# Start-up of the first mixer: input and weight loads, PE warm-up matmuls, norm gain in PSUM, RoPE tables, and index projections in a fixed engine order

A Trainium2 kernel in Tile, reviewed for correctness before it was run.

## The reference

~~~python
import jax, jax.numpy as jnp
from jax import lax
import numpy as np
D_MODEL = 1024
BATCH = 1
SEQ = 512
DEPTH = 2
CHUNK = 64
N_MIXERS = 2
ROPE_THETA = 500000.0
EPS = 1e-6
A_HEADS = 16
A_KV_HEADS = 4
A_HEAD_DIM = 64
A_ROT = A_HEAD_DIM // 4
IDX_HEADS = 8
IDX_DIM = 64
IDX_ROT = IDX_DIM // 4
IDX_TOPK_MAX = 256
IDX_WEIGHT_SCALE = (IDX_HEADS ** -0.5) * (IDX_DIM ** -0.5)
A_QBLK = CHUNK
A_IN = A_HEADS * A_HEAD_DIM + 2 * A_KV_HEADS * A_HEAD_DIM + IDX_HEADS * IDX_DIM + IDX_DIM + IDX_HEADS
B_HEADS = 16
B_NOPE = 64
B_ROPE = 32
B_V = 64
B_Q_LORA = 384
B_KV_LORA = 256
B_QBLK = 128
B_IN = B_Q_LORA + B_KV_LORA + B_ROPE
D_FF = 4 * D_MODEL
N_A = (DEPTH + 1) // 2
N_B = DEPTH // 2
kernel_name = 'chunk_causal_dsa_mla_hybrid'
def rms_norm(x, g):
    xf = x.astype(jnp.float32)
    y = xf * lax.rsqrt(jnp.mean(xf * xf, axis=-1, keepdims=True) + EPS)
    return (y * g.astype(jnp.float32)).astype(x.dtype)
def rope_angles(positions, rot_dim):
    inv = ROPE_THETA ** (-jnp.arange(0, rot_dim, 2, dtype=jnp.float32) / rot_dim)
    ang = positions.astype(jnp.float32)[..., None] * inv
    return jnp.cos(ang), jnp.sin(ang)
def apply_rope(x, cos, sin):
    half = x.shape[-1] // 2
    x1 = x[..., :half].astype(jnp.float32)
    x2 = x[..., half:].astype(jnp.float32)
    c = cos[:, :, None, :]
    s = sin[:, :, None, :]
    return jnp.concatenate([x1 * c - x2 * s, x2 * c + x1 * s], axis=-1).astype(x.dtype)
def partial_rope(x, cos, sin, rot):
    return jnp.concatenate([apply_rope(x[..., :rot], cos, sin), x[..., rot:]], axis=-1)
def dsa_mixer(h, w_in, w_out, cos_a, sin_a, cos_i, sin_i):
    bsz, seq, _ = h.shape
    f32 = jnp.float32
    n_q = A_HEADS * A_HEAD_DIM
    n_kv = A_KV_HEADS * A_HEAD_DIM
    n_qi = IDX_HEADS * IDX_DIM
    cuts = [n_q, n_q + n_kv, n_q + 2 * n_kv, n_q + 2 * n_kv + n_qi, n_q + 2 * n_kv + n_qi + IDX_DIM]
    proj = h @ w_in
    q, k, v, qi, ki, wi = jnp.split(proj, cuts, axis=-1)
    q = partial_rope(q.reshape(bsz, seq, A_HEADS, A_HEAD_DIM), cos_a, sin_a, A_ROT)
    k = partial_rope(k.reshape(bsz, seq, A_KV_HEADS, A_HEAD_DIM), cos_a, sin_a, A_ROT)
    v = v.reshape(bsz, seq, A_KV_HEADS, A_HEAD_DIM)
    qi = partial_rope(qi.reshape(bsz, seq, IDX_HEADS, IDX_DIM), cos_i, sin_i, IDX_ROT)
    ki = partial_rope(ki[:, :, None, :], cos_i, sin_i, IDX_ROT)[:, :, 0, :]
    wi = wi.astype(f32) * IDX_WEIGHT_SCALE
    top_k = min(IDX_TOPK_MAX, seq // 4)
    group = A_HEADS // A_KV_HEADS
    scale = A_HEAD_DIM ** -0.5
    key_pos = jnp.arange(seq)
    def block(i):
        start = i * A_QBLK
        qb = lax.dynamic_slice_in_dim(q, start, A_QBLK, axis=1)
        qib = lax.dynamic_slice_in_dim(qi, start, A_QBLK, axis=1)
        wib = lax.dynamic_slice_in_dim(wi, start, A_QBLK, axis=1)
        q_pos = start + jnp.arange(A_QBLK)
        chunk_end = (q_pos // CHUNK + 1) * CHUNK
        logits = jnp.einsum('bthd,bsd->bths', qib, ki, preferred_element_type=f32)
        score = jnp.einsum('bths,bth->bts', jax.nn.relu(logits), wib)
        visible = key_pos[None, :] < chunk_end[:, None]
        score = jnp.where(visible[None], score, -jnp.inf)
        _, sel = lax.top_k(score, top_k)
        sel_ok = sel < chunk_end[None, :, None]
        flat = sel.reshape(bsz, A_QBLK * top_k)[:, :, None, None]
        kg = jnp.take_along_axis(k, flat, axis=1).reshape(bsz, A_QBLK, top_k, A_KV_HEADS, A_HEAD_DIM)
        vg = jnp.take_along_axis(v, flat, axis=1).reshape(bsz, A_QBLK, top_k, A_KV_HEADS, A_HEAD_DIM)
        qg = qb.reshape(bsz, A_QBLK, A_KV_HEADS, group, A_HEAD_DIM)
        s = jnp.einsum('btgrd,btkgd->btgrk', qg, kg, preferred_element_type=f32) * scale
        s = jnp.where(sel_ok[:, :, None, None, :], s, -jnp.inf)
        p = jax.nn.softmax(s, axis=-1)
        o = jnp.einsum('btgrk,btkgd->btgrd', p.astype(vg.dtype), vg, preferred_element_type=f32)
        return o.reshape(bsz, A_QBLK, A_HEADS * A_HEAD_DIM).astype(h.dtype)
    o = lax.map(block, jnp.arange(seq // A_QBLK))
    o = jnp.moveaxis(o, 0, 1).reshape(bsz, seq, A_HEADS * A_HEAD_DIM)
    return o @ w_out
def mla_mixer(h, w_in, q_norm, kv_norm, w_q_up, w_kv_up, w_out, cos_b, sin_b):
    bsz, seq, _ = h.shape
    f32 = jnp.float32
    proj = h @ w_in
    cq, ckv, kr = jnp.split(proj, [B_Q_LORA, B_Q_LORA + B_KV_LORA], axis=-1)
    cq = rms_norm(cq, q_norm)
    ckv = rms_norm(ckv, kv_norm)
    qf = (cq @ w_q_up).reshape(bsz, seq, B_HEADS, B_NOPE + B_ROPE)
    q_nope, q_rope = qf[..., :B_NOPE], apply_rope(qf[..., B_NOPE:], cos_b, sin_b)
    kr = apply_rope(kr[:, :, None, :], cos_b, sin_b)[:, :, 0, :]
    kv = (ckv @ w_kv_up).reshape(bsz, seq, B_HEADS, B_NOPE + B_V)
    k_nope, v = kv[..., :B_NOPE], kv[..., B_NOPE:]
    scale = (B_NOPE + B_ROPE) ** -0.5
    key_pos = jnp.arange(seq)
    def block(i):
        start = i * B_QBLK
        qn = lax.dynamic_slice_in_dim(q_nope, start, B_QBLK, axis=1)
        qr = lax.dynamic_slice_in_dim(q_rope, start, B_QBLK, axis=1)
        s = (jnp.einsum('bthd,bshd->bhts', qn, k_nope, preferred_element_type=f32)
             + jnp.einsum('bthd,bsd->bhts', qr, kr, preferred_element_type=f32)) * scale
        q_pos = start + jnp.arange(B_QBLK)
        chunk_end = (q_pos // CHUNK + 1) * CHUNK
        mask = key_pos[None, :] < chunk_end[:, None]
        s = jnp.where(mask[None, None], s, -jnp.inf)
        p = jax.nn.softmax(s, axis=-1)
        o = jnp.einsum('bhts,bshd->bthd', p.astype(v.dtype), v, preferred_element_type=f32)
        return o.reshape(bsz, B_QBLK, B_HEADS * B_V).astype(h.dtype)
    o = lax.map(block, jnp.arange(seq // B_QBLK))
    o = jnp.moveaxis(o, 0, 1).reshape(bsz, seq, B_HEADS * B_V)
    return o @ w_out
def squared_relu_mlp(h, w_up, w_down):
    a = jax.nn.relu(h @ w_up)
    return (a * a) @ w_down
def setup_inputs(seed: int = 0) -> dict:
    key = jax.random.key(seed)
    ks = jax.random.split(key, 20)
    f32 = jnp.float32
    def nrm(k, shape, fan_in):
        return jax.random.normal(k, shape, f32) * (fan_in ** -0.5)
    def gain(k, shape):
        return 1.0 + 0.02 * jax.random.normal(k, shape, f32)
    x = jax.random.normal(ks[0], (BATCH, SEQ, D_MODEL), f32)
    starts = jax.random.randint(ks[1], (BATCH, 1), 0, 64, dtype=jnp.int32) * CHUNK
    positions = (starts + jnp.arange(SEQ, dtype=jnp.int32)[None, :]).astype(jnp.int32)
    return {
        'x': x,
        'positions': positions,
        'attn_norm': gain(ks[2], (DEPTH, D_MODEL)),
        'mlp_norm': gain(ks[3], (DEPTH, D_MODEL)),
        'a_w_in': nrm(ks[4], (N_A, D_MODEL, A_IN), D_MODEL),
        'a_w_out': nrm(ks[5], (N_A, A_HEADS * A_HEAD_DIM, D_MODEL), A_HEADS * A_HEAD_DIM),
        'b_w_in': nrm(ks[6], (N_B, D_MODEL, B_IN), D_MODEL),
        'b_q_norm': gain(ks[7], (N_B, B_Q_LORA)),
        'b_kv_norm': gain(ks[8], (N_B, B_KV_LORA)),
        'b_w_q_up': nrm(ks[9], (N_B, B_Q_LORA, B_HEADS * (B_NOPE + B_ROPE)), B_Q_LORA),
        'b_w_kv_up': nrm(ks[10], (N_B, B_KV_LORA, B_HEADS * (B_NOPE + B_V)), B_KV_LORA),
        'b_w_out': nrm(ks[11], (N_B, B_HEADS * B_V, D_MODEL), B_HEADS * B_V),
        'mlp_w_up': nrm(ks[12], (DEPTH, D_MODEL, D_FF), D_MODEL),
        'mlp_w_down': nrm(ks[13], (DEPTH, D_FF, D_MODEL), D_FF),
        'final_norm': gain(ks[14], (D_MODEL,)),
    }
def reference(x, positions, attn_norm, mlp_norm, a_w_in, a_w_out, b_w_in, b_q_norm, b_kv_norm,
              b_w_q_up, b_w_kv_up, b_w_out, mlp_w_up, mlp_w_down, final_norm):
    cos_a, sin_a = rope_angles(positions, A_ROT)
    cos_i, sin_i = rope_angles(positions, IDX_ROT)
    cos_b, sin_b = rope_angles(positions, B_ROPE)
    for i in range(DEPTH):
        h = rms_norm(x, attn_norm[i])
        j = i // N_MIXERS
        if i % N_MIXERS == 0:
            x = x + dsa_mixer(h, a_w_in[j], a_w_out[j], cos_a, sin_a, cos_i, sin_i)
        else:
            x = x + mla_mixer(h, b_w_in[j], b_q_norm[j], b_kv_norm[j], b_w_q_up[j],
                              b_w_kv_up[j], b_w_out[j], cos_b, sin_b)
        h = rms_norm(x, mlp_norm[i])
        x = x + squared_relu_mlp(h, mlp_w_up[i], mlp_w_down[i])
    return rms_norm(x, final_norm)
_drawn_inputs = setup_inputs
def setup_inputs(seed=0):
    import zlib
    import numpy as np
    out = dict(_drawn_inputs(seed))
    spreads = {}
    factors = {'b_q_norm': 8.0, 'b_kv_norm': 8.0, 'final_norm': 2.852}
    for name, (base, spread) in spreads.items():
        noise = np.random.default_rng([zlib.crc32(name.encode()), seed]).standard_normal(out[name].shape)
        drawn = base * np.exp(spread * noise) if base else spread * noise
        out[name] = __import__('jax').numpy.asarray(drawn.astype(out[name].dtype))
    for name, factor in factors.items():
        out[name] = (out[name] * factor).astype(out[name].dtype)
    return out
~~~

## The kernel before

This version passed the check below.

Parts that the change does not touch are left out, as marked.

~~~python
import math
from contextlib import ExitStack
import numpy as np
import concourse.bass as bass
import concourse.tile as tile
from concourse import mybir
from concourse._compat import with_exitstack
from concourse.masks import make_identity
F32 = mybir.dt.float32
F32R = mybir.dt.float32r
I32 = mybir.dt.int32
AF = mybir.ActivationFunctionType
OP = mybir.AluOpType
PSUM = bass.MemoryType.PSUM
P = 128
D = 1024
S = 512
NT = S // P
KD = D // P
CHUNK = 64
EPS = 1e-6
THETA = 500000.0
A_HEADS = 16
A_KV = 4
HD = 64
A_ROT = 16
IDX_HEADS = 8
IDX_SCALE = (IDX_HEADS ** -0.5) * (64 ** -0.5)
TOPK = 128
QI0, KI0, WI0 = 1536, 2048, 2112
B_HEADS = 16
B_NOPE = 64
B_ROPE = 32
B_QL = 384
B_KVL = 256
B_IN = B_QL + B_KVL + B_ROPE
DFF = 4096
NEG = -1.0e30
FILL = -1.5 * 2.0 ** 127
TAKEN = -1.75 * 2.0 ** 127
RAWS = 3
WBUFS = 5
class Weights:
    def __init__(self, nc, raws, parts, ones):
        self.nc, self.raws, self.parts, self.ones = nc, raws, parts, ones
        self.items, self.raw, self.done = [], [], []
        self.taken = 0
    def add(self, src, a, n, engs="ap", heads=None):
        self.items.append((src, a, n, engs, heads))
    def quarters(self, w, n):
# ... lines 51 to 54 left out
        def load():
            for i in range(4):
                t = self.quads.tile([P, k * n], F32, name="quad", tag="quad", bufs=4)
# ... lines 58 to 66 left out
        for fn, early in ((load, True), (made(1, (0, 1, 0), (1, 3, 1)), False), (made(1, (1, 3, 0)), False),
                          (made(1, (1, 2, 1)), False), (made(0), False), (made(2), False), (made(3), False)):
            self.items.append((fn, k, n, "ap", early))
    def ahead(self, n):
        while len(self.done) < min(self.taken + n, len(self.items)):
            self.convert()
    def rows(self, w, c0, c1, nk, engs="ap"):
        n = c1 - c0
        per = 1024 // n
# ... lines 76 to 78 left out
    def fetch(self):
        i = len(self.raw)
        if i < len(self.items):
# ... lines 82 to 85 left out
            raw = self.raws.tile([P, a * n], F32, name=f"w{i}_raw", tag="raw")
            self.nc.sync.dma_start(raw.rearrange("p (a n) -> p a n", a=a), src)
            self.raw.append(raw)
    def convert(self):
# ... lines 90 to 101 left out
        hi = self.parts.tile([P, a * n], F32R, name=f"w{i}_hi", tag="whi")
        lo = self.parts.tile([P, a * n], F32R, name=f"w{i}_lo", tag="wlo")
# ... lines 104 to 127 left out
        while len(self.raw) < min(len(self.done) + RAWS, len(self.items)):
            self.fetch()
    def take(self, count=1, held=0):
        out = []
        for n in range(count):
# ... lines 133 to 135 left out
            self.taken += 1
        while len(self.done) < min(self.taken + WBUFS - count - held, len(self.items)):
            self.convert()
        return out
class Plan:
# ... lines 141 to 143 left out
    def at(self, step, rank, fn):
        self.steps.setdefault(step, []).append((rank, len(self.steps[step]) if step in self.steps else 0, fn))
    def filler(self, step, rate, gen):
        self.fill.append((step, rate, gen))
    def step(self, s):
        for _, _, fn in sorted(self.steps.pop(s, []), key=lambda e: e[:2]):
            fn()
    def run(self):
        first, last = min(self.steps), max(self.steps)
        credit = 0.0
        for s in range(first, last + 1):
            self.step(s)
            if self.fill and self.fill[0][0] <= s:
                credit = min(credit + self.fill[0][1], 1.9)
            while credit >= 1.0 and self.fill and self.fill[0][0] <= s:
                if next(self.fill[0][2], "end") == "end":
                    self.fill.pop(0)
                else:
                    credit -= 1.0
        for _, _, gen in self.fill:
# ... lines 164 to 167 left out
def trunk(ctx: ExitStack, tc: tile.TileContext, x, positions, attn_norm, mlp_norm, a_w_in, a_w_out,
# ... lines 169 to 171 left out
    const = ctx.enter_context(tc.tile_pool(name="const", bufs=1))
    raws = ctx.enter_context(tc.tile_pool(name="raws", bufs=RAWS))
    parts = ctx.enter_context(tc.tile_pool(name="parts", bufs=WBUFS))
    psum = ctx.enter_context(tc.tile_pool(name="psum", bufs=1, space=PSUM))
    def bank(name, i):
        return psum.tile([P, 512], F32, name=name, tag=f"bank{i}")
    class Banks:
        def __init__(self, *ids):
            self.ids, self.n = ids, 0
        def __call__(self, name):
            self.n += 1
            return bank(name, self.ids[(self.n - 1) % len(self.ids)])
    def mm3(ps, lh, ll, rh, rl, first, last):
        nc.tensor.matmul(ps, lh, rh, start=first, stop=False)
        nc.tensor.matmul(ps, lh, rl, start=False, stop=False)
        nc.tensor.matmul(ps, ll, rh, start=False, stop=last)
    ones = const.tile([P, 1], F32, name="ones")
    nc.vector.memset(ones, 1.0)
    neghalf = const.tile([P, 1], F32, name="neghalf")
    nc.vector.memset(neghalf, -0.5)
    lead = const.tile([P, 72], F32, name="lead")
    nc.gpsimd.memset(lead, 0.0)
    nc.gpsimd.memset(lead[:, 64:65], -3.25)
    table = const.tile([P, 2], F32, name="table")
    nc.scalar.activation(table[:, 0:1], ones, AF.Sin)
    W = Weights(nc, raws, parts, ones)
    W.rows(a_w_in[0][0:3 * P], 1536, 1828, 3, "av")
    W.rows(a_w_in[0][3 * P:6 * P], 1536, 1828, 3, "ap")
    W.rows(a_w_in[0][6 * P:8 * P], 1536, 1828, 2, "ap")
    W.rows(a_w_in[0], 1828, 2120, KD)
    W.rows(a_w_in[0], 1024, 1536, KD)
    W.rows(a_w_in[0], 0, 512, KD)
    W.rows(a_w_in[0], 512, 1024, KD)
    W.rows(a_w_out[0], 0, D, KD)
    FB = 512
    NB = DFF // FB
    def mlp_weights(i):
        def up(b):
            for c in range(FB // 256):
                c0 = b * FB + c * 256
                W.rows(mlp_w_up[i], c0, c0 + 256, KD, "ap" if b else "ap2")
        def down(b):
            W.rows(mlp_w_down[i][b * FB:(b + 1) * FB, :], 0, D, FB // P)
        up(0)
        for b in range(1, NB):
# ... lines 217 to 219 left out
    def group_weights(g):
        engs = ("av", "ap", "pp", "pp")[g]
        W.rows(b_w_q_up[0], g * 384, (g + 1) * 384, 3, engs)
        W.add(b_w_kv_up[0][:, g * 512:(g + 1) * 512].rearrange("(k p) c -> p k c", p=P), 2, 512, engs, 4)
    def quarter_weights(q):
        W.rows(b_w_out[0][q * 256:(q + 1) * 256, :], 0, D, 2, "pp")
    mlp_weights(0)
    W.rows(b_w_in[0], 0, 336, KD, "av")
    W.rows(b_w_in[0], 336, B_IN, KD, "av")
    for g in range(3):
        group_weights(g)
# ... lines 231 to 235 left out
    ht = ctx.enter_context(tc.tile_pool(name="ht", bufs=1, reuse_waits="tile"))
    pad = ctx.enter_context(tc.tile_pool(name="pad", bufs=1))
    tail = pad.tile([P, 40], F32, name="tail")
    nc.gpsimd.memset(tail, 0.0)
    def gain(pool, row, n, tag="gain"):
        g = pool.tile([P, n], F32, name="gain", tag=tag)
        nc.sync.dma_start(g, bass.AP(tensor=row.tensor, offset=row.offset, ap=[[0, P], [1, n]]))
        return g
    def halves(g):
        out = [bank("g_ps", c) for c in range(2)]
        for c in range(2):
            nc.scalar.copy(out[c], g[:, c * 512:(c + 1) * 512])
        return out
    xt = [const.tile([P, D], F32, name=f"x{t}") for t in range(NT)]
    for t in (1, 2, 3, 0):
        nc.sync.dma_start(xt[t], x[0, t * P:(t + 1) * P, :])
        if t == 1:
            g_row = ht.tile([1, D], F32, name="g_row", tag="h", bufs=2)
            nc.sync.dma_start(g_row, attn_norm[0:1])
        W.fetch()
    posi = ht.tile([NT, P], I32, name="posi", tag="gain")
    nc.sync.dma_start(posi, positions.rearrange("o (t p) -> (o t) p", p=P))
    one_row = const.tile([1, P], F32, name="one_row")
    nc.vector.memset(one_row, 1.0)
    g_first = [bank("g_ps", c) for c in range(2)]
    for c in range(2):
        nc.tensor.matmul(g_first[c], one_row, g_row[:, c * 512:(c + 1) * 512], start=True, stop=True)
    ident = const.tile([P, P], F32, name="ident")
    make_identity(nc, ident)
    smask = const.tile([P, 512], F32, name="smask")
    nc.gpsimd.memset(smask, 0.0)
    nc.gpsimd.memset(smask[0:CHUNK, 512 - CHUNK:512], NEG)
    ropeC, ropeS = {}, {}
    def rope_tables():
        with tc.tile_pool(name="trig", bufs=1) as tp:
            nf = {"a": A_ROT // 2, "b": B_ROPE // 2}
            n = nf["a"] + nf["b"]
            inv = tp.tile([P, n], F32, name="inv")
            j = 0
            for key, rot in (("a", A_ROT), ("b", B_ROPE)):
                e = -np.arange(0, rot, 2, dtype=np.float32) / np.float32(rot)
                for v in np.power(np.float32(THETA), e):
                    nc.gpsimd.memset(inv[:, j:j + 1], float(v))
                    j += 1
            posf = tp.tile([NT, P], F32, name="posf")
            nc.vector.tensor_copy(posf, posi)
            ps = bank("pos_ps", 4)
            nc.tensor.transpose(ps[:, :NT], posf, ident[:NT, :NT])
            pos = tp.tile([P, NT], F32, name="pos")
            nc.vector.tensor_copy(pos, ps[:, :NT])
            ang = tp.tile([P, 2, NT, n], F32, name="ang")
            for t in range(NT):
                nc.vector.tensor_scalar(ang[:, 0, t, :], inv, pos[:, t:t + 1], None, op0=OP.mult)
            c1 = 6.28125
            c2 = float(np.float32(round((2 * math.pi - c1) * 2 ** 22) / 2 ** 22))
            c3 = float(np.float32(2 * math.pi - c1 - c2))
            big = float(1.5 * 2 ** 23)
            k = tp.tile([P, 2, NT, n], F32, name="turns")
            nc.vector.tensor_scalar(k[:, 0], ang[:, 0], float(1 / (2 * math.pi)), None, op0=OP.mult)
            nc.vector.tensor_scalar(k[:, 1], k[:, 0], 0.25, None, op0=OP.add)
            nc.vector.tensor_scalar(k, k, big, None, op0=OP.add)
            nc.vector.tensor_scalar(k, k, -big, None, op0=OP.add)
            nc.vector.tensor_copy(ang[:, 1], ang[:, 0])
            for c in (c1, c2, c3):
                nc.vector.scalar_tensor_tensor(ang, k, -c, ang, op0=OP.mult, op1=OP.add)
            nc.vector.tensor_scalar(ang[:, 1], ang[:, 1], float(math.pi / 2), None, op0=OP.add)
            lim = float(np.float32(3.1415925))
            nc.vector.tensor_scalar(ang, ang, -lim, lim, op0=OP.max, op1=OP.min)
            sc = tp.tile([P, 2, NT, n], F32, name="sincos")
            nc.scalar.activation(sc, ang, AF.Sin)
            j = 0
            for key in ("a", "b"):
                h = nf[key]
                C = const.tile([P, NT, 2 * h], F32, name="ropeC_" + key)
                Sn = const.tile([P, NT, 2 * h], F32, name="ropeS_" + key)
                nc.vector.tensor_copy(C[:, :, 0:h], sc[:, 1, :, j:j + h])
                nc.vector.tensor_copy(C[:, :, h:2 * h], sc[:, 1, :, j:j + h])
                nc.vector.tensor_scalar(Sn[:, :, 0:h], sc[:, 0, :, j:j + h], -1.0, None, op0=OP.mult)
                nc.vector.tensor_copy(Sn[:, :, h:2 * h], sc[:, 0, :, j:j + h])
                ropeC[key], ropeS[key] = C, Sn
                j += h
    def rope(eng, pool, key, t, base, heads, stride):
        C, Sn = ropeC[key], ropeS[key]
        w = C.shape[2]
        h = w // 2
        p0 = list(base.ap[0])
        straight = bass.AP(tensor=base.tensor, offset=base.offset, ap=[p0, [stride, heads], [1, w]])
        swapped = bass.AP(tensor=base.tensor, offset=base.offset + h,
                          ap=[p0, [stride, heads], [-h, 2], [1, h]])
        c = C[:, t, :][:, None, :].to_broadcast([P, heads, w])
        s = Sn[:, t, :][:, None, :].to_broadcast([P, heads, w])
        u = pool.tile([P, heads, w], F32, name="rope_u", tag="rope", bufs=4)
        v = pool.tile([P, heads, w], F32, name="rope_v", tag="rope", bufs=4)
        eng.tensor_tensor(v.rearrange("p a (b c) -> p a b c", b=2), swapped,
                          s.rearrange("p a (b c) -> p a b c", b=2), op=OP.mult)
        eng.tensor_tensor(u, straight, c, op=OP.mult)
        eng.tensor_add(straight, u, v)
    def rope_out(pool, key, t, dst, ps, first, heads, stride, free):
        C, Sn = ropeC[key], ropeS[key]
        w = C.shape[2]
        h = w // 2
        base = ps[:, first:first + w]
        p0 = list(base.ap[0])
        straight = bass.AP(tensor=base.tensor, offset=base.offset, ap=[p0, [stride, heads], [1, w]])
        swapped = bass.AP(tensor=base.tensor, offset=base.offset + h, ap=[p0, [stride, heads], [-h, 2], [1, h]])
        to = dst[:, first:first + w]
        to = bass.AP(tensor=to.tensor, offset=to.offset, ap=[list(to.ap[0]), [stride, heads], [1, w]])
        c = C[:, t, :][:, None, :].to_broadcast([P, heads, w])
        s = Sn[:, t, :][:, None, :].to_broadcast([P, heads, w])
        v = ps[:, free:free + heads * w].rearrange("p (a b) -> p a b", a=heads)
        u = pool.tile([P, heads, w], F32, name="rope_u", tag="rope", bufs=4)
        nc.vector.tensor_tensor(v.rearrange("p a (b c) -> p a b c", b=2), swapped,
                                s.rearrange("p a (b c) -> p a b c", b=2), op=OP.mult)
        nc.vector.tensor_tensor(u, straight, c, op=OP.mult)
        return nc.vector.tensor_add(to, v, u)
    def rms(pool, dst, src, g, n):
        ss = pool.tile([P, 1], F32, name="rs_s", tag="rs", bufs=8)
        nc.scalar.activation(dst, src, AF.Square, accum_out=ss)
        y = pool.tile([P, 1], F32, name="rs_y", tag="rs", bufs=8)
        nc.vector.tensor_scalar(y, ss, 1.0 / n, EPS, op0=OP.mult, op1=OP.add)
        power = nc.gpsimd.tensor_tensor(y, y, neghalf, op=OP.pow)
        for c in range(0, n, 512):
            cs = slice(c, min(c + 512, n))
            nc.vector.scalar_tensor_tensor(dst[:, cs], src[:, cs], y, g[c // 512] if type(g) is list else g[:, cs],
                                           op0=OP.mult, op1=OP.mult)
        return power
    half_sums = []
    def rms_half(dst, src, g, c, done=None):
        cs = slice(c * 512, (c + 1) * 512)
        if c == 0:
            half_sums.append(ht.tile([P, 2], F32, name="rs_s", tag="rs2", bufs=3))
        ss = half_sums[-1]
        nc.scalar.activation(dst[:, cs], src[:, cs], AF.Square, scale=D ** -0.5, accum_out=ss[:, c:c + 1])
        if c == 1:
            half_sums.pop()
            y = ht.tile([P, 1], F32, name="rs_y", tag="rs", bufs=8)
            nc.vector.tensor_scalar(y, ss[:, 0:1], ss[:, 1:2], EPS, op0=OP.add, op1=OP.add)
            nc.gpsimd.tensor_tensor(y, y, neghalf, op=OP.pow)
            for i in range(2):
                cs = slice(i * 512, (i + 1) * 512)
                nc.vector.scalar_tensor_tensor(dst[:, cs], src[:, cs], y, g[:, cs], op0=OP.mult, op1=OP.mult)
                if done is not None:
                    done(cs)
    def to_feature_major(src, nk, hi, lo, t, banks):
        for k0 in range(0, nk, 4):
            n = min(4, nk - k0)
            ps = banks("tps")
            for k in range(n):
                nc.tensor.transpose(ps[:, k * P:(k + 1) * P], src[:, (k0 + k) * P:(k0 + k + 1) * P], ident)
            pv = ps[:, :n * P].rearrange("p (k t) -> p k t", k=n)
            h = hi[:, k0:k0 + n, t * P:(t + 1) * P]
# ... lines 387 to 390 left out
    class Norm:
        def __init__(self, row, g=None, lag=1):
            self.lag = lag
            self.g = gain(ht, row, D) if g is None else g
            self.hi = ht.tile([P, KD, S], F32R, name="hT_hi", tag="hT_hi")
            self.lo = ht.tile([P, KD, S], F32R, name="hT_lo", tag="hT_lo")
            self.h, self.y = {}, {}
            self.banks = Banks(2, 3)
        def gains(self, t):
            h = self.h[t] = ht.tile([P, D], F32, name="h", tag="h", bufs=2)
            for c in range(2):
                cs = slice(c * 512, (c + 1) * 512)
                nc.vector.tensor_mul(h[:, cs], xt[t][:, cs], self.g[c])
        def factor(self, pool, t):
            junk = pool.tile([P, D], mybir.dt.bfloat16, name="junk", tag="junk", bufs=1)
            ss, y = lead[:, 2 * t:2 * t + 1], lead[:, 2 * t + 1:2 * t + 2]
            self.y[t] = y
            nc.scalar.activation(junk, xt[t], AF.Square, accum_out=ss)
            nc.vector.tensor_scalar(y, ss, 1.0 / D, EPS, op0=OP.mult, op1=OP.add)
            nc.gpsimd.tensor_tensor(y, y, neghalf, op=OP.pow)
        def scale(self, t):
            h = self.h[t] = ht.tile([P, D], F32, name="h", tag="h", bufs=2)
            self.power = rms(ht, h, xt[t], self.g, D)
        def turn(self, t):
            with tc.high_priority(60):
                self.turned = to_feature_major(self.h.pop(t), KD, self.hi, self.lo, t, self.banks)
        def follow(self, t, c):
            if c == 0:
                return
            if self.lag == 2 and t >= 2:
                self.turn(t - 2)
            self.scale(t)
            if self.lag == 1 and t:
                self.turn(t - 1)
    def proj_rows(hi, lo, t, ws, cw, ps, c0=0):
        ks = [(wh, wl, i) for wh, wl in ws for i in range(wh.shape[1])]
# ... lines 427 to 433 left out
    def out_proj(oh, ol, banks, after=None, held=0, ws=None, tiles=range(NT)):
        n = oh.shape[1]
        if ws is None:
            ws = W.take(n, held)
        for t in tiles:
            for c in range(2):
                cs = slice(c * 512, (c + 1) * 512)
                ps = banks("wo_ps")
                for j in range(n):
                    wh, wl = ws[j]
                    mm3(ps, oh[:, j, t * P:(t + 1) * P], ol[:, j, t * P:(t + 1) * P], wh[:, 0, cs], wl[:, 0, cs],
                        j == 0, j == n - 1)
                    if j % 2 == 1 and j < n - 1:
                        yield
                nc.vector.tensor_add(xt[t][:, cs], ps, xt[t][:, cs])
                if after is not None:
                    after(t, c)
                yield
    PTW = 3 * 384 + 4 * P
    def plan_heads(plan, pool, scale, masks, passes, vv, groups, wide=0, free=0):
        S_B, T_B, T_B3 = Banks(0, 1), Banks(2, 3), Banks(2, 3, 7)
        O = {}
        rings = []
        p_ring = [ht.tile([P, 2, 512], F32, name="p", tag="h", bufs=2) for _ in range(2)]
        rb_ring = ht.tile([P, 2, 4, 2, 64], F32, name="rb", tag="gain")
        def head(h, b, pair):
            H = {}
            def unit(qb, s):
                N = (qb + 1) * P
                U = {}
                def scores():
# ... lines 465 to 467 left out
                    for i, (l, r) in enumerate(pp):
                        nc.tensor.matmul(ps[:, :N], l[:, qb * P:(qb + 1) * P], r[:, :N],
                                         start=i == 0, stop=i == len(pp) - 1)
                def top():
                    if "sums" not in pair:
                        pair["sums"] = pool.tile([P, 8], F32, name="sums", tag="sums", bufs=3)
                    U["m"] = pool.tile([P, 1], F32, name="m", tag="m", bufs=4)
# ... lines 475 to 477 left out
                def expo():
                    c = 4 * (h % 2) + qb
                    nc.scalar.activation(U["p"][:, :N], U["p"][:, :N], AF.Exp, bias=U["m"], scale=-1.0,
                                         accum_out=pair["sums"][:, c:c + 1])
                def turn():
                    U["pt"] = (T_B3 if h // 2 < free else T_B)("pt_ps")
                    for kb in range(qb + 1):
# ... lines 485 to 488 left out
                def part_hi():
                    if not rings:
                        rings.extend(ht.tile([P, 2, PTW], F32R, name=n, tag=t)
# ... lines 492 to 521 left out
            def merge_copy():
                if j == 0:
                    pair["o"] = pool.tile([P, S], F32, name="o", tag="o", bufs=2)
# ... lines 525 to 532 left out
        def pair_end(hp, b, pair):
            q = next(i for i in range(len(groups)) if sum(groups[:i + 1]) > hp)
            k = hp - sum(groups[:q])
            def spread():
                r = pool.tile([P, 8], F32, name="rsum", tag="sums", bufs=3)
# ... lines 538 to 540 left out
                nc.gpsimd.tensor_tensor(rb, src, ones[:, None, None, :].to_broadcast([P, 4, 2, 64]), op=OP.mult)
            def turn():
                pair["R"] = bank("R", 6)
                for qb in range(NT):
# ... lines 545 to 548 left out
            def part_hi():
                if k == 0:
                    O[q] = tuple(pool.tile([P, groups[q], S], F32R, name=n, tag=f"{n}{groups[q]}",
                                           bufs=min(2, groups.count(groups[q]))) for n in ("oh", "ol"))
                nc.gpsimd.tensor_tensor(O[q][0][:, k], pair["o"], ones.to_broadcast([P, S]), op=OP.mult)
            def part_lo():
                nc.gpsimd.tensor_sub(O[q][1][:, k], pair["o"], O[q][0][:, k].bitcast(F32))
            def norm_half(j):
                if j == 0:
                    pair["o"] = pool.tile([P, S], F32, name="o", tag="o", bufs=2)
                    nc.scalar.copy(pair["o"], pair["R"])
                rows = slice(64 * j, 64 * j + 64)
                nc.vector.tensor_mul(pair["o"][rows], pair["po"][j][rows], pair["o"][rows])
            if hp < wide:
                plan.at(b + 10, 7, spread)
                plan.at(b + 12, 2, turn)
                plan.at(b + 13, 2, lambda: norm_half(0))
                plan.at(b + 14, 2, lambda: norm_half(1))
                end = b + 15
            else:
                plan.at(b + 11, 7, spread)
                plan.at(b + 16, 2, turn)
                plan.at(b + 17, 2, norm)
                end = b + 18
# ... lines 573 to 580 left out
    def mixer_a():
        with ExitStack() as sa:
            att = sa.enter_context(tc.tile_pool(name="attA", bufs=1, reuse_waits="tile"))
            vva = att.tile([P, NT, A_KV * 128 + 64], F32R, name="vva")
            knat = att.tile([P, NT, A_KV, HD], F32, name="knat")
            qnat = [att.tile([P, NT, 512], F32, name=f"qnat{i}") for i in range(2)]
            bias = {qb: att.tile([P, (qb + 1) * P], F32, name=f"bias{qb}") for qb in range(1, NT)}
            with ExitStack() as sp:
                pr = sp.enter_context(tc.tile_pool(name="projA", bufs=1, reuse_waits="tile"))
                nm = Norm(None, g_first)
                hi, lo = nm.hi, nm.lo
                inat = [pr.tile([P, 584], F32, name=f"inat{t}") for t in range(NT)]
                f_b, g_b = Banks(4, 5, 6, 7), Banks(0, 1, 2, 3)
                ips = {t: bank("ip", 4 + t) for t in range(1, NT)}
                def out_of(dst, ps, t):
                    nc.scalar.activation(dst, ps, AF.Copy, scale=nm.y[t])
                def idx_rows(t, k0, ws):
                    wh, wl = ws
                    for i in range(wh.shape[1]):
                        k = k0 + i
                        mm3(ips[t][:, :292], hi[:, k, t * P:(t + 1) * P], lo[:, k, t * P:(t + 1) * P],
                            wh[:, i, :], wl[:, i, :], k == 0, k == KD - 1)
                def idx_tile(t, ws):
                    a0, a1 = (1828, 2120) if t else (KI0, KI0 + 64)
                    ps = g_b("ip")
                    run(proj_rows(hi, lo, t, ws, a1 - a0, ps, a0 - 1828))
                    out_of(inat[t][:, a0 - QI0:a1 - QI0], ps[:, :a1 - a0], t)
                nm.gains(1)
                nm.turn(1)
                w0 = W.take(1, 2)[0]
                idx_rows(1, 0, w0)
                nm.gains(2)
                nm.turn(2)
                nm.factor(pr, 1)
                idx_rows(2, 0, w0)
                w1 = W.take(1, 2)[0]
                idx_rows(1, 3, w1)
                nm.gains(3)
                nm.turn(3)
                nm.factor(pr, 2)
                idx_rows(3, 0, w0)
                idx_rows(2, 3, w1)
                idx_rows(3, 3, w1)
                nm.gains(0)
                nm.turn(0)
                rope_tables()
                nm.factor(pr, 3)
                w2 = W.take(1, 2)[0]
                for t in range(1, NT):
                    idx_rows(t, 6, w2)
                    out_of(inat[t][:, :292], ips[t][:, :292], t)
                nm.factor(pr, 0)
                def proj_tiles(banks, done):
                    ps = [banks("pp") for _ in range(NT)]
                    for c in range(4):
                        wh, wl = W.take()[0]
                        for t in range(NT):
                            for i in range(2):
# ... lines 639 to 644 left out
                def kv_done(t, ps):
                    out_of(knat[:, t].rearrange("p g d -> p (g d)"), ps[:, 0:256], t)
                    v = pr.tile([P, A_KV, 64], F32, name="v", tag="v", bufs=2)
                    out_of(v, ps[:, 256:512].rearrange("p (g d) -> p g d", g=A_KV), t)
                    w = vva[:, t, 0:64]
                    vh, vl = (bass.AP(tensor=w.tensor, offset=w.offset + o, ap=[list(w.ap[0]), [128, A_KV], [1, 64]])
                              for o in (64, 128))
                    nc.scalar.copy(vh, v)
                    nc.gpsimd.tensor_sub(vl, v, vh.bitcast(F32))
                    nc.gpsimd.tensor_sub(vva[:, t, 0:64], v[:, 0], vva[:, t, 64:128].bitcast(F32))
                    rope(nc.gpsimd, att, "a", t, knat[:, t, 0, 0:16], A_KV, HD)
                def q_done(i, t, ps):
                    out_of(qnat[i][:, t, :], ps, t)
                    rope(nc.gpsimd, att, "a", t, qnat[i][:, t, 0:16], 8, HD)
                with tc.manual_schedule(engines={mybir.EngineType.PE}):
                    ws = W.take(3)
                    for t in (1, 2, 3, 0):
                        idx_tile(t, ws)
                        if t == 0:
                            rope(nc.vector, att, "a", t, inat[t][:, 512:528], 1, HD)
                        else:
                            rope(nc.vector, att, "a", t, inat[t][:, 0:16], 9, HD)
                            nc.vector.tensor_scalar(inat[t][:, 576:584], inat[t][:, 576:584], IDX_SCALE, None, op0=OP.mult)
                    side = proj_tiles(f_b, kv_done)
                    for _ in range(6):
                        next(side)
                    T_B, S_B = Banks(2, 3), Banks(0, 1)
                    qis, qps = [], {}
                    def q_turn(hp):
                        ps = T_B("qip")
                        for t in range(1, NT):
                            nc.tensor.transpose(ps[:, t * P:(t + 1) * P], inat[t][:, hp * P:(hp + 1) * P], ident)
                        return ps
                    qps[0] = q_turn(0)
                    next(side)
                    ki1 = pr.tile([P, S], F32R, name="ki1")
                    ki2 = pr.tile([P, S], F32R, name="ki2")
                    ps = bank("kip", 1)
                    for t in range(NT):
                        nc.tensor.transpose(ps[:64, t * P:(t + 1) * P], inat[t][:, 512:576], ident)
                    nc.scalar.copy(ki1[0:64], ps[0:64])
                    nc.scalar.copy(ki1[64:128], ps[0:64])
# ... lines 687 to 689 left out
                    def rounds(qb):
                        for _ in range(TOPK // 8):
                            m8 = att.tile([P, 8], F32, name="m8", tag="m8", bufs=6)
                            nc.vector.max(m8, acc[qb])
                            yield
                            nc.vector.match_replace(out=acc[qb], in_to_replace=m8, in_values=acc[qb], imm_value=TAKEN)
                            yield
                        nc.scalar.activation(acc[qb], acc[qb], AF.Relu, bias=lead[:, 64:65], scale=-2.0 ** -126)
                        nc.scalar.activation(acc[qb], acc[qb], AF.Copy, bias=-2.0 ** 100, scale=2.0 ** 102)
                    def turns():
                        yield from tops[0]
                        for _ in range(TOPK // 8):
# ... lines 702 to 711 left out
                    def score(qb, h):
                        N = (qb + 1) * P
# ... lines 714 to 722 left out
                        r = acc[qb] if h == 0 else pr.tile([P, 512], F32, name="relu", tag="relu", bufs=4)[:, :N]
# ... lines 724 to 735 left out
                    for h in range(IDX_HEADS):
                        if h % 2 == 0:
                            ps = qps.pop(h // 2) if h // 2 in qps else q_turn(h // 2)
                        q = pr.tile([P, S - P], F32R, name="qis", tag="qis", bufs=8)
# ... lines 740 to 757 left out
            at = sa.enter_context(tc.tile_pool(name="attA2", bufs=1, reuse_waits="tile"))
            plan = Plan()
            K, Q = {}, {}
            def plan_keys(g):
                E = {}
                def turn():
                    E["ps"] = bank("kT", 6)
                    for t in range(NT):
                        nc.tensor.transpose(E["ps"][:64, t * P:(t + 1) * P], knat[:, t, g, :], ident)
                def part():
                    k1 = at.tile([P, S], F32R, name="k1", tag="k1", bufs=2)
                    k2 = at.tile([P, S], F32R, name="k2", tag="k2", bufs=2)
# ... lines 770 to 778 left out
            def plan_queries(hp):
                E = {}
                def turn():
                    E["ps"] = bank("qT", 6)
                    c = (hp % 4) * P
                    for t in range(NT):
                        nc.tensor.transpose(E["ps"][:, t * P:(t + 1) * P], qnat[hp // 4][:, t, c:c + P], ident)
                def part(j):
                    src = E["ps"][64 * j:64 * j + 64]
                    q = at.tile([P, S], F32R, name="qs", tag="qs", bufs=4)
# ... lines 789 to 802 left out
            O = plan_heads(plan, at, HD ** -0.5, masks, passes, lambda h, kb: vva[:, kb, h // 4 * 128:][:, 0:192], (4, 2, 2), 2, 4)
# ... lines 804 to 831 left out
    def mixer_b(nm):
        with ExitStack() as sa:
            at = sa.enter_context(tc.tile_pool(name="attB", bufs=1, reuse_waits="tile"))
            cq_hi = at.tile([P, 3, S], F32R, name="cq_hi")
            cq_lo = at.tile([P, 3, S], F32R, name="cq_lo")
            ck_hi = at.tile([P, 2, S], F32R, name="ck_hi")
            ck_lo = at.tile([P, 2, S], F32R, name="ck_lo")
            NK = 3
            kh = [at.tile([96, S], F32R, name=f"kh{i}") for i in range(NK)]
            kl = [at.tile([96, S], F32R, name=f"kl{i}") for i in range(NK)]
            V, QN = {}, {}
            def values(g, t, w, banks):
                if t == 0:
                    V[g] = at.tile([P, NT, 4, P], F32R, name="vv", tag="vv", bufs=2)
# ... lines 846 to 853 left out
            def queries(g, t, ws, banks):
                if t == 0:
                    QN[g] = at.tile([P, NT, 384], F32, name="qn", tag="qn", bufs=2)
# ... lines 857 to 863 left out
            with ExitStack() as sp:
                pr = sp.enter_context(tc.tile_pool(name="projB", bufs=1, reuse_waits="tile"))
                gb = pr.tile([P, B_QL + B_KVL], F32, name="g_b")
# ... lines 867 to 869 left out
                nats = [pr.tile([P, B_IN], F32, name=f"nat{t}") for t in range(NT)]
# ... lines 871 to 888 left out
                for t in range(NT):
                    part(t, ws, 1)
                    nat = nats[t]
                    sq = sqs[t] = pr.tile([P, B_IN], F32, name="sq", tag="sq", bufs=2)
# ... lines 893 to 904 left out
            a2 = sa.enter_context(tc.tile_pool(name="attB2", bufs=1, reuse_waits="tile"))
            plan = Plan()
            WK, Q = {0: WK0}, {}
# ... lines 908 to 917 left out
            def plan_keys(hp):
                E = {}
# ... lines 920 to 936 left out
            def plan_queries(h, s):
                E = {}
                def turn():
                    ps = E["ps"] = bank("qbT", 6)
                    c = (h % 4) * 96
                    for t in range(NT):
                        nc.tensor.transpose(ps[:96, t * P:(t + 1) * P], QN[h // 4][:, t, c:c + 96], ident)
                def part():
                    qh = a2.tile([96, S], F32R, name="qh", tag="qh", bufs=2)
                    ql = a2.tile([96, S], F32R, name="ql", tag="ql", bufs=2)
# ... lines 947 to 960 left out
            O = plan_heads(plan, a2, (B_NOPE + B_ROPE) ** -0.5, masks, passes,
# ... lines 962 to 977 left out
    def mlp(i, nm, follower):
        with ExitStack() as sm:
            mp = sm.enter_context(tc.tile_pool(name=f"mlp{i}", bufs=1, reuse_waits="tile"))
# ... lines 981 to 991 left out
            def up(b):
                u = mp.tile([P, 4, S], F32, name="u", tag="u", bufs=2)
# ... lines 994 to 1012 left out
            def part(v):
                lh = mp.tile([P, 2, S // 2], F32R, name="lh", tag="lh", bufs=8)
                ll = mp.tile([P, 2, S // 2], F32R, name="ll", tag="ll", bufs=8)
# ... lines 1016 to 1070 left out
    class Final:
        def __init__(self):
            self.g = gain(ht, final_norm, D)
        def follow(self, t, c):
            if c == 0:
                self.o = ht.tile([P, D], F32, name="fo", tag="h", bufs=2)
# ... lines 1077 to 1082 left out
_INS = ['x', 'positions', 'attn_norm', 'mlp_norm', 'a_w_in', 'a_w_out', 'b_w_in', 'b_q_norm', 'b_kv_norm',
        'b_w_q_up', 'b_w_kv_up', 'b_w_out', 'mlp_w_up', 'mlp_w_down', 'final_norm']
_OUTS = [((1, S, D), 'float32')]
def kernel(**inputs):
# ... lines 1087 to 1090 left out
    for name in _INS:
        a = np.ascontiguousarray(inputs[name])
        arrays[f"in_{name}_dram"] = a
        args.append(nc.dram_tensor(f"in_{name}_dram", a.shape, mybir.dt.from_np(a.dtype), kind="ExternalInput").ap())
    for i, (shape, dtype) in enumerate(_OUTS):
        args.append(nc.dram_tensor(f"out_{i}_dram", shape, mybir.dt.from_np(np.dtype(dtype)),
# ... lines 1097 to 1102 left out
~~~

## The change

The change shortens the start of the kernel. The first weight block is split so that its 128-row part arrives and converts sooner, the first x tile comes in two halves, and the norm gain is broadcast by a DMA on the ACT queue and copied to PSUM. Ten throw-away matmuls keep TensorE busy while the loads run. The RoPE angle work is cut into pieces with its scratch in a PSUM bank, and PE, ACT and DVE follow a hand-written order.

~~~diff
--- before.py
+++ after.py
@@ -194,9 +194,10 @@
     nc.gpsimd.memset(lead[:, 64:65], -3.25)
     table = const.tile([P, 2], F32, name="table")
     nc.scalar.activation(table[:, 0:1], ones, AF.Sin)
     W = Weights(nc, raws, parts, ones)
-    W.rows(a_w_in[0][0:3 * P], 1536, 1828, 3, "av")
+    W.rows(a_w_in[0][0:P], 1536, 1828, 1)
+    W.rows(a_w_in[0][P:3 * P], 1536, 1828, 2, "av")
     W.rows(a_w_in[0][3 * P:6 * P], 1536, 1828, 3, "ap")
     W.rows(a_w_in[0][6 * P:8 * P], 1536, 1828, 2, "ap")
     W.rows(a_w_in[0], 1828, 2120, KD)
     W.rows(a_w_in[0], 1024, 1536, KD)
@@ -246,75 +247,83 @@
         for c in range(2):
             nc.scalar.copy(out[c], g[:, c * 512:(c + 1) * 512])
         return out
     xt = [const.tile([P, D], F32, name=f"x{t}") for t in range(NT)]
-    for t in (1, 2, 3, 0):
-        nc.sync.dma_start(xt[t], x[0, t * P:(t + 1) * P, :])
-        if t == 1:
-            g_row = ht.tile([1, D], F32, name="g_row", tag="h", bufs=2)
-            nc.sync.dma_start(g_row, attn_norm[0:1])
-        W.fetch()
-    posi = ht.tile([NT, P], I32, name="posi", tag="gain")
-    nc.sync.dma_start(posi, positions.rearrange("o (t p) -> (o t) p", p=P))
-    one_row = const.tile([1, P], F32, name="one_row")
-    nc.vector.memset(one_row, 1.0)
-    g_first = [bank("g_ps", c) for c in range(2)]
-    for c in range(2):
-        nc.tensor.matmul(g_first[c], one_row, g_row[:, c * 512:(c + 1) * 512], start=True, stop=True)
+    g_wide = ht.tile([P, D], F32, name="g_wide", tag="gain")
+    with tc.high_priority(2000):
+        nc.scalar.dma_start(g_wide, bass.AP(tensor=attn_norm.tensor, offset=attn_norm.offset, ap=[[0, P], [1, D]]))
+        nc.vector.memset(xt[0][:, 0:P], 1.0)
+        rest = bank("rest", 7)
+        for _ in range(10):
+            nc.tensor.matmul(rest[:, 0:P], xt[0][:, 0:P], xt[0][:, 0:P], start=True, stop=True)
+    posi = ht.tile([NT, P], I32, name="posi", tag="h", bufs=2)
+    with tc.manual_schedule(engines={mybir.EngineType.SP}):
+        for t in (1, 2, 3, 0):
+            for c in range(2 if t == 1 else 1):
+                cs = slice(c * 512, (c + 1) * 512) if t == 1 else slice(0, D)
+                nc.sync.dma_start(xt[t][:, cs], x[0, t * P:(t + 1) * P, cs])
+            W.fetch()
+            if t == 1:
+                W.fetch()
+                nc.sync.dma_start(posi, positions.rearrange("o (t p) -> (o t) p", p=P))
+    g_first = halves(g_wide)
     ident = const.tile([P, P], F32, name="ident")
     make_identity(nc, ident)
     smask = const.tile([P, 512], F32, name="smask")
     nc.gpsimd.memset(smask, 0.0)
     nc.gpsimd.memset(smask[0:CHUNK, 512 - CHUNK:512], NEG)
     ropeC, ropeS = {}, {}
-    def rope_tables():
-        with tc.tile_pool(name="trig", bufs=1) as tp:
-            nf = {"a": A_ROT // 2, "b": B_ROPE // 2}
-            n = nf["a"] + nf["b"]
-            inv = tp.tile([P, n], F32, name="inv")
-            j = 0
-            for key, rot in (("a", A_ROT), ("b", B_ROPE)):
-                e = -np.arange(0, rot, 2, dtype=np.float32) / np.float32(rot)
-                for v in np.power(np.float32(THETA), e):
-                    nc.gpsimd.memset(inv[:, j:j + 1], float(v))
-                    j += 1
-            posf = tp.tile([NT, P], F32, name="posf")
-            nc.vector.tensor_copy(posf, posi)
-            ps = bank("pos_ps", 4)
-            nc.tensor.transpose(ps[:, :NT], posf, ident[:NT, :NT])
-            pos = tp.tile([P, NT], F32, name="pos")
-            nc.vector.tensor_copy(pos, ps[:, :NT])
-            ang = tp.tile([P, 2, NT, n], F32, name="ang")
-            for t in range(NT):
-                nc.vector.tensor_scalar(ang[:, 0, t, :], inv, pos[:, t:t + 1], None, op0=OP.mult)
-            c1 = 6.28125
-            c2 = float(np.float32(round((2 * math.pi - c1) * 2 ** 22) / 2 ** 22))
-            c3 = float(np.float32(2 * math.pi - c1 - c2))
-            big = float(1.5 * 2 ** 23)
-            k = tp.tile([P, 2, NT, n], F32, name="turns")
-            nc.vector.tensor_scalar(k[:, 0], ang[:, 0], float(1 / (2 * math.pi)), None, op0=OP.mult)
-            nc.vector.tensor_scalar(k[:, 1], k[:, 0], 0.25, None, op0=OP.add)
-            nc.vector.tensor_scalar(k, k, big, None, op0=OP.add)
-            nc.vector.tensor_scalar(k, k, -big, None, op0=OP.add)
-            nc.vector.tensor_copy(ang[:, 1], ang[:, 0])
-            for c in (c1, c2, c3):
-                nc.vector.scalar_tensor_tensor(ang, k, -c, ang, op0=OP.mult, op1=OP.add)
-            nc.vector.tensor_scalar(ang[:, 1], ang[:, 1], float(math.pi / 2), None, op0=OP.add)
-            lim = float(np.float32(3.1415925))
-            nc.vector.tensor_scalar(ang, ang, -lim, lim, op0=OP.max, op1=OP.min)
-            sc = tp.tile([P, 2, NT, n], F32, name="sincos")
-            nc.scalar.activation(sc, ang, AF.Sin)
-            j = 0
-            for key in ("a", "b"):
-                h = nf[key]
-                C = const.tile([P, NT, 2 * h], F32, name="ropeC_" + key)
-                Sn = const.tile([P, NT, 2 * h], F32, name="ropeS_" + key)
-                nc.vector.tensor_copy(C[:, :, 0:h], sc[:, 1, :, j:j + h])
-                nc.vector.tensor_copy(C[:, :, h:2 * h], sc[:, 1, :, j:j + h])
-                nc.vector.tensor_scalar(Sn[:, :, 0:h], sc[:, 0, :, j:j + h], -1.0, None, op0=OP.mult)
-                nc.vector.tensor_copy(Sn[:, :, h:2 * h], sc[:, 0, :, j:j + h])
-                ropeC[key], ropeS[key] = C, Sn
-                j += h
+    NF = {"a": A_ROT // 2, "b": B_ROPE // 2}
+    nf = sum(NF.values())
+    pos = lead[:, 8:8 + NT]
+    def token_positions(tp):
+        posf = tp.tile([NT, P], F32, name="posf")
+        nc.vector.tensor_copy(posf, posi)
+        ps = bank("pos_ps", 4)
+        nc.tensor.transpose(ps[:, :NT], posf, ident[:NT, :NT])
+        inv = tp.tile([P, nf], F32, name="inv")
+        j = 0
+        for key, rot in (("a", A_ROT), ("b", B_ROPE)):
+            e = -np.arange(0, rot, 2, dtype=np.float32) / np.float32(rot)
+            for v in np.power(np.float32(THETA), e):
+                nc.gpsimd.memset(inv[:, j:j + 1], float(v))
+                j += 1
+        return ps, inv
+    def angles(tp, inv):
+        both = bank("ang", 4)
+        ang, turns = (both[:, o:o + 2 * NT * nf].rearrange("p (a t n) -> p a t n", a=2, t=NT) for o in (0, 256))
+        for t in range(NT):
+            nc.vector.tensor_scalar(ang[:, 0, t, :], inv, pos[:, t:t + 1], None, op0=OP.mult)
+        c1 = 6.28125
+        c2 = float(np.float32(round((2 * math.pi - c1) * 2 ** 22) / 2 ** 22))
+        c3 = float(np.float32(2 * math.pi - c1 - c2))
+        big = float(1.5 * 2 ** 23)
+        k = tp.tile([P, 2, NT, nf], F32, name="turns")
+        nc.vector.tensor_scalar(turns[:, 0], ang[:, 0], float(1 / (2 * math.pi)), None, op0=OP.mult)
+        nc.vector.tensor_scalar(turns[:, 1], turns[:, 0], 0.25, None, op0=OP.add)
+        nc.vector.tensor_scalar(turns, turns, big, None, op0=OP.add)
+        nc.vector.tensor_scalar(k, turns, -big, None, op0=OP.add)
+        nc.vector.tensor_copy(ang[:, 1], ang[:, 0])
+        for c in (c1, c2, c3):
+            nc.vector.scalar_tensor_tensor(ang, k, -c, ang, op0=OP.mult, op1=OP.add)
+        nc.vector.tensor_scalar(ang[:, 1], ang[:, 1], float(math.pi / 2), None, op0=OP.add)
+        lim = float(np.float32(3.1415925))
+        nc.vector.tensor_scalar(ang, ang, -lim, lim, op0=OP.max, op1=OP.min)
+        sc = turns
+        nc.scalar.activation(sc, ang, AF.Sin)
+        return sc
+    def rope_tables(sc):
+        j = 0
+        for key in ("a", "b"):
+            h = NF[key]
+            C = const.tile([P, NT, 2 * h], F32, name="ropeC_" + key)
+            Sn = const.tile([P, NT, 2 * h], F32, name="ropeS_" + key)
+            nc.vector.tensor_copy(C[:, :, 0:h], sc[:, 1, :, j:j + h])
+            nc.vector.tensor_copy(C[:, :, h:2 * h], sc[:, 1, :, j:j + h])
+            nc.vector.tensor_scalar(Sn[:, :, 0:h], sc[:, 0, :, j:j + h], -1.0, None, op0=OP.mult)
+            nc.vector.tensor_copy(Sn[:, :, h:2 * h], sc[:, 0, :, j:j + h])
+            ropeC[key], ropeS[key] = C, Sn
+            j += h
     def rope(eng, pool, key, t, base, heads, stride):
         C, Sn = ropeC[key], ropeS[key]
         w = C.shape[2]
         h = w // 2
@@ -400,13 +409,14 @@
             h = self.h[t] = ht.tile([P, D], F32, name="h", tag="h", bufs=2)
             for c in range(2):
                 cs = slice(c * 512, (c + 1) * 512)
                 nc.vector.tensor_mul(h[:, cs], xt[t][:, cs], self.g[c])
-        def factor(self, pool, t):
+        def squares(self, pool, t):
             junk = pool.tile([P, D], mybir.dt.bfloat16, name="junk", tag="junk", bufs=1)
+            nc.scalar.activation(junk, xt[t], AF.Square, accum_out=lead[:, 2 * t:2 * t + 1])
+        def factor(self, t):
             ss, y = lead[:, 2 * t:2 * t + 1], lead[:, 2 * t + 1:2 * t + 2]
             self.y[t] = y
-            nc.scalar.activation(junk, xt[t], AF.Square, accum_out=ss)
             nc.vector.tensor_scalar(y, ss, 1.0 / D, EPS, op0=OP.mult, op1=OP.add)
             nc.gpsimd.tensor_tensor(y, y, neghalf, op=OP.pow)
         def scale(self, t):
             h = self.h[t] = ht.tile([P, D], F32, name="h", tag="h", bufs=2)
@@ -604,33 +614,51 @@
                     a0, a1 = (1828, 2120) if t else (KI0, KI0 + 64)
                     ps = g_b("ip")
                     run(proj_rows(hi, lo, t, ws, a1 - a0, ps, a0 - 1828))
                     out_of(inat[t][:, a0 - QI0:a1 - QI0], ps[:, :a1 - a0], t)
-                nm.gains(1)
-                nm.turn(1)
-                w0 = W.take(1, 2)[0]
-                idx_rows(1, 0, w0)
-                nm.gains(2)
-                nm.turn(2)
-                nm.factor(pr, 1)
-                idx_rows(2, 0, w0)
-                w1 = W.take(1, 2)[0]
-                idx_rows(1, 3, w1)
-                nm.gains(3)
-                nm.turn(3)
-                nm.factor(pr, 2)
-                idx_rows(3, 0, w0)
-                idx_rows(2, 3, w1)
-                idx_rows(3, 3, w1)
-                nm.gains(0)
-                nm.turn(0)
-                rope_tables()
-                nm.factor(pr, 3)
-                w2 = W.take(1, 2)[0]
-                for t in range(1, NT):
-                    idx_rows(t, 6, w2)
-                    out_of(inat[t][:, :292], ips[t][:, :292], t)
-                nm.factor(pr, 0)
+                with tc.manual_schedule(engines={mybir.EngineType.PE, mybir.EngineType.Activation,
+                                                 mybir.EngineType.DVE}):
+                    nm.gains(1)
+                    w0, w1 = W.take(1, 4)[0], W.take(1, 4)[0]
+                    nm.turn(1)
+                    idx_rows(1, 0, w0)
+                    idx_rows(1, 1, w1)
+                    w2 = W.take(1, 4)[0]
+                    nm.gains(2)
+                    nm.turn(2)
+                    idx_rows(2, 0, w0)
+                    idx_rows(2, 1, w1)
+                    pos_ps, inv = token_positions(pr)
+                    w3 = W.take(1, 4)[0]
+                    nm.gains(3)
+                    idx_rows(1, 3, w2)
+                    nm.turn(3)
+                    nc.vector.tensor_copy(pos, pos_ps[:, :NT])
+                    nm.squares(pr, 1)
+                    W.ahead(1)
+                    idx_rows(2, 3, w2)
+                    idx_rows(3, 0, w0)
+                    idx_rows(3, 1, w1)
+                    idx_rows(3, 3, w2)
+                    nm.squares(pr, 2)
+                    nm.gains(0)
+                    nm.factor(1)
+                    nm.factor(2)
+                    W.ahead(2)
+                    idx_rows(1, 6, w3)
+                    nm.turn(0)
+                    out_of(inat[1][:, :292], ips[1][:, :292], 1)
+                    nm.squares(pr, 3)
+                    idx_rows(2, 6, w3)
+                    W.ahead(3)
+                    sc = angles(pr, inv)
+                    out_of(inat[2][:, :292], ips[2][:, :292], 2)
+                    nm.factor(3)
+                    idx_rows(3, 6, w3)
+                    nm.squares(pr, 0)
+                    out_of(inat[3][:, :292], ips[3][:, :292], 3)
+                    rope_tables(sc)
+                    nm.factor(0)
                 def proj_tiles(banks, done):
                     ps = [banks("pp") for _ in range(NT)]
                     for c in range(4):
                         wh, wl = W.take()[0]
~~~

## The check

The check is the build for the chip, then a run in the instruction-level simulator with its race detector on. The run must end, and the outputs must be finite and agree with the reference within bounds. The ways it can end:

A. it passes
B. a data race: two accesses to the same memory (SBUF, PSUM or DRAM) that nothing orders, a PSUM bank conflict among them
C. a semaphore race: a wait that different increments can meet, or an increment or clear that is not ordered with a wait and can change what the wait sees
D. deadlock or hang: instructions wait on each other for ever, whether the build finds the cycle, the simulator stops, or the run times out
E. NaN or inf turns up in an output or on the way
F. wrong values: finite, but they differ from the reference by more than the check allows
G. a read of memory that was never written or still holds another tile's data, or an access out of bounds
H. the build refuses the kernel: no space, an operand or instruction that the hardware rules do not allow, or a check of the builder such as low-precision accumulation
I. the chip stops the program with an error

## The review, before the run

**Slot order under fixed schedules (most risk).** PE, ACT and DVE now run one block in written order. A slot that only a later instruction on the same chain frees would therefore be a deadlock at build.

- Tag `h` (2 slots) is written in the order `posi`, h1, h2, h3, h0.
  - `posi` is loaded right after the second fetch and is read by `tensor_copy(posf, posi)`, which stands after `nm.gains(2)` on DVE.
  - h2 therefore cannot have `posi`'s slot. It can have h1's, which the eight transposes of `nm.turn(1)` free earlier in the text.
  - Slots come from a free pool, so this works. A strict rotation would lock here, so this place deserves the least trust.
- Tag `raw` has 3 slots, and five fetches are issued up front.
  - The SP order is x1a, x1b, w0, w1, posi, x2, w2, x3, w3, x0, w4.
  - w3 waits for the conversion of item 0, and w4 for that of item 1. Neither conversion needs x0: they need w0, w1 and, on DVE, `gains(1)`. There is no cycle.
- Tags `whi`/`wlo` have 5 slots.
  - `take(1, 4)` bounds conversion ahead by taken+5-1-4 = taken, so four takes hold items 0 to 3.
  - `ahead(1)` uses the fifth slot.
  - `ahead(2)` needs item 0, last read by `idx_rows(3, 0, w0)`. `ahead(3)` needs item 1, last read by `idx_rows(3, 1, w1)`. Both reads stand earlier.
  - `W.take(3)` then converts items 7 and 8 over items 2 and 3, whose readers are also earlier.

**PSUM banks.**
- Bank 7: `rest`, then `ips[3]`. Only PE touches `rest`, and the later group opens with `start`.
- Bank 4: `pos_ps` is read into `pos` before `angles` first writes `ang`. `rope_tables(sc)` empties it before `proj_tiles` takes it.
- Banks 0 and 1: ACT fills them in `halves`, and `gains(0)` is the last reader before `idx_tile`.
- Banks 2 and 3: each `turn` waits for the reads of the turn before.

**PSUM operand rules.** `ang` covers columns 0:192 and `turns` covers 256:448, one 2 KiB bank, all fp32. Each DVE instruction has at most one PSUM tensor input. The three `scalar_tensor_tensor(ang, k, -c, ang, ...)` read `k` from SBUF and `ang` from PSUM. The Trainium skill's PSUM page allows at most one PSUM tensor input per VectorE instruction and requires 4-byte writes; both hold.

**Uninitialised reads.** `ang[:, 0]` is complete after the four t steps, and `ang[:, 1]` is copied before the full-range updates. Both halves of `turns` are written before `big` is added. The warm-up reads only `xt[0][:, 0:P]`, which the memset wrote. The later x0 DMA conflicts with the memset and the matmuls on a tracked tile, so it waits.

**Accumulation.** The blocks are k = 0; 1,2; 3,4,5; 6,7, matching 1, 2, 3 and 2 weight rows. For t = 1, 2, 3 the calls come in k order, so `start` is first and `stop` last. Each `turn(t)` precedes its readers.

**Factors.** `squares(t)` precedes `factor(t)` for every t. `nm.y[t]` is set before each `out_of`, and `factor(0)` precedes the second block. `pos` takes `lead[:, 8:12]`, apart from the factors in 0:8 and the constant at 64. The omitted lines could use those columns as zeros, but columns 0:8 were already overwritten before.

**Gain load.** `ap=[[0, P], [1, D]]` is the same broadcast as `gain`, issued on ACT. `g_wide` fits the `gain` slot and is free after the two copies.

**Space.** `projA` gains `posf`, `inv` and `turns`, about 1.4 KB per partition. The removed `trig` pool held about 2.9 KB beside it, and `one_row` is gone.

**Numerics.** The gain is now copied exactly. The rounding trick still rounds to fp32 on each PSUM write, and the matmul order per tile is unchanged, so top-k selection should not move.

**Names.** `one_row`, `g_row` and the old `factor(pool, t)` have no remaining use in the visible code.

Chances: A 82, B 2, C 1, D 6, E 1, F 2, G 1, H 4, I 1.

Forecast: A

## The result

The version passed the check. It also gave the right result on a Trainium2 chip.

## Which parts matter

Each of these was run through the same check:

- the change without its part at lines 250 to 262 (from `for t in (1, 2, 3, 0):`) of the kernel before: passed the check

## Why

As far as the printed code shows, the version passes because every slot and bank that the fixed order of PE, ACT and DVE reuses is given back, and every factor it uses is set, by an instruction written earlier. One part-out run is shown: with the old loads at lines 250 to 262 restored, the rest of the change also passed. So the ordered block, the weight split and the PSUM angles do not need the new loads, and the full version shows that the new loads work with them.

**Tag `h`, two slots.** The writes come in the order `posi`, h of tile 1, 2, 3, 0. `posi` is read by `nc.vector.tensor_copy(posf, posi)`, which DVE reaches only after `nm.gains(2)`. The second `gains` must therefore get the slot of tile 1, whose transposes in `nm.turn(1)` stand earlier. Had slots gone round in strict turn, `gains(2)` would have waited for a read behind it on the same engine. With the old loads `posi` sits in tag `gain`, so only the full version tests this.

**Weight slots, five.** `take(1, 4)` converts no further than the four items taken. `W.ahead(1)` fills the fifth slot. `W.ahead(2)` needs the slot of item 0, last read by `idx_rows(3, 0, w0)`. `W.ahead(3)` needs that of item 1, last read by `idx_rows(3, 1, w1)`. Both readers stand earlier. An `ahead(2)` ahead of its reader would risk a wait on later code (not run).

**Row offsets.** The items hold 1, 2, 3 and 2 row blocks, and tiles 1, 2 and 3 each use offsets 0, 1, 3, 6. An offset of 3 left beside `w1` would have paired the wrong rows and given finite, wrong scores (not run). The three open groups sit in banks 5, 6 and 7, so no group's `start` touches another's bank.

**Bank 4.** It holds `pos_ps`, then `ang` and `turns`, then a projection. `nc.vector.tensor_copy(pos, pos_ps[:, :NT])` stands before `angles`. In the reverse order, the first write of `ang` would wait for the slot of `pos_ps`, whose reader would be later on the same DVE order: a deadlock (not run).

**PSUM inputs.** `k` is an SBUF tile, so `scalar_tensor_tensor(ang, k, -c, ang, ...)` reads one PSUM tensor. The Trainium skill's PSUM page says that a second PSUM input to a VectorE instruction reads as zeros with no error. Leaving `k` in `turns` would have broken the limit of one PSUM input (not run).

**Factors.** `squares(t)` precedes `factor(t)` for all four tiles. The slip here would raise no memory fault: `lead` is set to 0.0, so a factor computed first would give (0 + 1e-6)^-0.5 = 1000, finite and from written memory. A `factor` after its `out_of` fails sooner, because `nm.y[t]` would be missing when the kernel is traced. Neither was run.

**Warm-up.** The ten matmuls read `xt[0][:, 0:P]` after the memset. The DMA of x0 writes the same tile and is ordered behind them. Bank 7 then goes to `ips[3]`, whose first matmul has `start` true.

**Loads.** Five weight fetches meet three raw slots. The fourth waits for the conversion of item 0, which needs its own load but not x0, so x0 behind it on SP cannot close a cycle.

The evidence does not settle which of these orders is tight, since none was disturbed alone. The omitted lines decide which engine empties each transpose and converts each weight. No time is shown, so the gain from the warm-up or the new order is unknown.

## On a chip

A simulator pass leaves open whether the chip keeps the one-PSUM-input rule and bank exclusion in the same way; the Trainium skill's PSUM page says that breaking the first makes the second input read as zeros without an error, and whether the simulator models that is not shown. Here a Trainium2 run also gave the right result, which rests on the result shown; speed rests on nothing shown.

## The review in hindsight

The review was right, and the deciding step was to walk each reused slot along the written order. It put least trust in tag `h` and closed it with "h2 therefore cannot have `posi`'s slot. It can have h1's", which the pass agrees with. The count of taken + 5 - 1 - 4 = taken for the weight slots, and the pairing of `ahead(2)` and `ahead(3)` with their last readers, were worked with real numbers.

One closing was weak. For `pos = lead[:, 8:8 + NT]` it argued that "columns 0:8 were already overwritten before", which does not by itself clear columns 8 to 11. The run closed that point, not the argument.

It also stated that `squares(t)` precedes `factor(t)` without saying why it matters. With `lead` zeroed, the wrong order would give a finite factor of 1000 and no unwritten read, so this deserved a line of its own.

## What to carry to other kernels

When engines are put in a hand-written order, list each reused slot and bank and check that the last reader or writer of the old tile stands before the first writer of the new one on every engine involved, or needs nothing that stands behind that writer. When a helper is split in two and its scratch was zeroed beforehand, check the order of the halves by hand, because no unwritten-memory check can see a wrong one. When vector scratch moves into PSUM, count the PSUM tensor inputs of each VectorE instruction: apart from the inputs that the PSUM page exempts, such as those of `match_replace`, more than one breaks a rule for which the chip reports no error.
